# A change to a kernel

A Trainium2 kernel in raw Bass. Each change is traced through the code before it is run; then its result is given, and at the end why.

## The inputs

From the reference program:

~~~python
D_MODEL = 1024
BATCH = 1
SEQ = 2048
DEPTH = 1
N_MIXERS = 4
EPS = 1e-6
Q_BLOCK = 128
CHUNK = 64
ML_HEADS = 8
ML_DV = D_MODEL // ML_HEADS
ML_DQK = D_MODEL // (2 * ML_HEADS)
SB_HEADS = 16
SB_DH = D_MODEL // SB_HEADS
FX_HEADS = 16
FX_DH = D_MODEL // FX_HEADS
GLA_HEADS = 4
GLA_DK = D_MODEL // (2 * GLA_HEADS)
GLA_DV = D_MODEL // GLA_HEADS
GLA_RANK = 16
GLA_TAU = 16.0
D_FF = ((8 * D_MODEL + 3 * 256 - 1) // (3 * 256)) * 256
ML_IN = 2 * ML_HEADS * ML_DQK + 2 * ML_HEADS * ML_DV + 2 * ML_HEADS
SB_IN = 3 * SB_HEADS * SB_DH
FX_IN = 4 * FX_HEADS * FX_DH + FX_HEADS
GLA_IN = 2 * GLA_HEADS * GLA_DK + 2 * GLA_HEADS * GLA_DV + GLA_RANK
kernel_name = 'hybrid_mlstm_stickbreak_fox_gla_trunk'
_drawn_inputs = setup_inputs
def setup_inputs(seed: int = 0) -> dict:
    key = jax.random.key(seed)
    keys = jax.random.split(key, 26)
    f32 = jnp.float32
    def nrm(i, shape, scale):
        return jax.random.normal(keys[i], shape, f32) * scale
    n_ml = len(range(0, DEPTH, N_MIXERS))
    n_sb = len(range(1, DEPTH, N_MIXERS))
    n_fx = len(range(2, DEPTH, N_MIXERS))
    n_gla = len(range(3, DEPTH, N_MIXERS))
    d = D_MODEL
    ml_b_if = jnp.concatenate([
        jnp.broadcast_to(nrm(10, (n_ml, ML_HEADS), 0.1), (n_ml, ML_HEADS)),
        jnp.linspace(3.0, 6.0, ML_HEADS, dtype=f32)[None, :] + nrm(11, (n_ml, ML_HEADS), 0.1)], axis=-1)
    return {
        'x': nrm(0, (BATCH, SEQ, d), 1.0),
        'mix_norm_g': 1.0 + nrm(1, (DEPTH, d), 0.05),
        'ffn_norm_g': 1.0 + nrm(2, (DEPTH, d), 0.05),
        'ffn_w_gate': nrm(3, (DEPTH, d, D_FF), d ** -0.5),
        'ffn_w_up': nrm(4, (DEPTH, d, D_FF), d ** -0.5),
        'ffn_w_down': nrm(5, (DEPTH, D_FF, d), D_FF ** -0.5),
        'ml_w_in': nrm(6, (n_ml, d, ML_IN), d ** -0.5),
        'ml_b_if': ml_b_if,
        'ml_norm_g': 1.0 + nrm(7, (n_ml, ML_HEADS * ML_DV), 0.05),
        'ml_w_out': nrm(8, (n_ml, ML_HEADS * ML_DV, d), (ML_HEADS * ML_DV) ** -0.5),
        'sb_w_in': nrm(9, (n_sb, d, SB_IN), d ** -0.5),
        'sb_w_out': nrm(12, (n_sb, SB_HEADS * SB_DH, d), (SB_HEADS * SB_DH) ** -0.5),
        'fx_w_in': nrm(13, (n_fx, d, FX_IN), d ** -0.5),
        'fx_b_f': jnp.linspace(2.0, 5.0, FX_HEADS, dtype=f32)[None, :] + nrm(14, (n_fx, FX_HEADS), 0.1),
        'fx_q_norm_g': 1.0 + nrm(15, (n_fx, FX_DH), 0.05),
        'fx_k_norm_g': 1.0 + nrm(16, (n_fx, FX_DH), 0.05),
        'fx_w_out': nrm(17, (n_fx, FX_HEADS * FX_DH, d), (FX_HEADS * FX_DH) ** -0.5),
        'gla_w_in': nrm(18, (n_gla, d, GLA_IN), d ** -0.5),
        'gla_w_gate_up': nrm(19, (n_gla, GLA_RANK, GLA_HEADS * GLA_DK), GLA_RANK ** -0.5),
        'gla_b_gate': nrm(20, (n_gla, GLA_HEADS * GLA_DK), 0.1),
        'gla_norm_g': 1.0 + nrm(21, (n_gla, GLA_HEADS * GLA_DV), 0.05),
        'gla_w_out': nrm(22, (n_gla, GLA_HEADS * GLA_DV, d), (GLA_HEADS * GLA_DV) ** -0.5),
    }
def setup_inputs(seed=0):
    import zlib
    import numpy as np
    out = dict(_drawn_inputs(seed))
    spreads = {}
    factors = {}
    for name, (base, spread) in spreads.items():
        noise = np.random.default_rng([zlib.crc32(name.encode()), seed]).standard_normal(out[name].shape)
        drawn = base * np.exp(spread * noise) if base else spread * noise
        out[name] = jnp.asarray(drawn.astype(out[name].dtype))
    for name, factor in factors.items():
        out[name] = (out[name] * factor).astype(out[name].dtype)
    return out
~~~

## The kernel

This version passes the check below. Parts that the changes do not touch are left out, as marked.

~~~python
from contextlib import ExitStack
import concourse.bass as bass
from concourse import mybir
F32 = mybir.dt.float32
F32R = mybir.dt.float32r
BF16 = mybir.dt.bfloat16
ALU = mybir.AluOpType
ACT = mybir.ActivationFunctionType
AX_X = mybir.AxisListType.X
P = 128
D = 1024
SEQ = 2048
HEADS = 8
# ... lines 14 to 18 left out
HALVES = 2
TOK = SEQ // HALVES
TILES = TOK // P
NB = 512
TBS = TOK // NB
VW = DV + 1
BLOCKS = 24
GROUPS = FF // (2 * P)
# ... lines 27 to 31 left out
PG = BLOCKS // 2
PU = 7 * PG
# ... lines 34 to 38 left out
OP_UNITS = 16
# ... lines 40 to 58 left out
def down_load_of(kind, n):
    return next(i for i, (k, a, b, _) in enumerate(DOWN_LOADS) if k == kind and a <= n < b)
def unit_at(g, q):
    if g < 2:
        return 2 * g + q if q < 2 else 4 + g if q == 2 else 3 + 4 * g + q
    if g == PG - 1 and q > 4:
        return 7 * g + 11 - q
    return 7 * g + q
def unit_of(n):
    return next((g, q) for g in range(PG) for q in range(7) if unit_at(g, q) == n)
def act_at(h, g, i):
    n = (2 * i - 1 + g if i < 3 else 2 + 2 * g + i) if g < 2 else 4 * g + i
    return h * 4 * PG + n
def dve_at(h, g, i):
    n = (g + 1 if i == 1 else 2 * g + i + 1) if g < 2 else 3 * g + i
    return h * 3 * PG + n
def sum_at(h, g, i):
    n = (2 * g + i if i < 3 else 2 * i - 1 + g) if g < 2 else 4 * g + i
    return h * 4 * PG + n
OUT_ORDER = ([(0, 0), (1, 0)] + [pair for c in range(3, 8) for pair in ((c - 3, 1), (c - 1, 0))]
             + [(5, 1), (6, 1), (7, 0), (7, 1)])
def out_at(h, c, jj):
    return h * 16 + OUT_ORDER.index((c, jj)) + 1
def made_of(i, part=0):
    return i if i < 4 else 4 + 3 * (i - 4) + part
def mlstm_layer(nc, x, mix_norm_g, ffn_norm_g, w_gate, w_up, w_down, w_in, b_if, norm_g, w_out, out):
# ... lines 85 to 91 left out
    with ExitStack() as ctx:
# ... lines 93 to 96 left out
        def region(nbytes):
            at = top[0]
            top[0] += -(-nbytes // 32) * 32
            return at
        def place(name, at, shape, dt):
            return nc.alloc_sbuf_tensor_at(name, shape, dt, offset=at)
# ... lines 103 to 107 left out
        KB = 1024
        r_u = region(64 * KB)
        r_v = region(TILES * HEADS * VW * 4)
        r_q = region(32 * KB + 512)
        r_a = region(16 * KB)
        r_b = region(16 * KB)
        r_c = region(28 * KB + HEADS * VW * 4)
        u_hi = place("u_hi", r_u, [P, TBS, KD, NB], F32R)
        u_lo = place("u_lo", r_u + 32 * KB, [P, TBS, KD, NB], F32R)
        t23_op = place("t23_op", r_c, [P, 2, 2, 4, NB], F32R)
        t4_op = place("t4_op", r_v, [P, 4, 2, 4, P], F32R)
        x_at = [r_q + 16 * KB, r_a, r_a + 4 * KB, r_a + 8 * KB, r_q + 20 * KB, r_q + 24 * KB, r_q + 28 * KB,
                r_v + 28 * KB]
        x_in = [place(f"x_in{i}", at, [P, D], F32) for i, at in enumerate(x_at)]
        gain1 = place("gain1", r_q + 12 * KB, [P, D], F32)
        t_rows0 = [place(f"t_rows0_{i}", r_u + (16 + 2 * i) * KB, [P, NB], F32) for i in range(3)]
        raw_first = place("raw_first", r_c + 24 * KB, [P, KD, 2 * P], F32)
        pring_at = [r_a + 12 * KB, r_q + 8 * KB, r_b + 8 * KB, r_q, r_q + 4 * KB, r_q + 12 * KB]
        pring = [place(f"pring{i}", at, [P, 2, NB], F32R) for i, at in enumerate(pring_at)]
        raw = [place(f"raw{s}", at, [P, KD, 2 * P], F32) for s, at in enumerate((r_b, r_v + 16 * KB))]
        pkept = [[place(f"pkept{s}_{i}", r_q + at * KB, [P, NB], F32) for i, at in enumerate(ats)]
                 for s, ats in enumerate(((20, 22, 16, 18), (24, 26, 28, 30)))]
        if_w = place("if_w", r_b + 12 * KB, [P, KD, P], F32R)
        cols = place("cols", r_a + 8 * KB, [P, TOK], F32)
        t0, t1, t2, t3 = [place(f"t{i}", r_v + (24 + 2 * i) * KB, [HEADS, NB], F32) for i in range(4)]
        t4 = place("t4", r_b + 12 * KB, [HEADS, NB], F32)
        qkc = [place(f"qkc{s}", at, [P, 8, P], F32) for s, at in enumerate((r_c, r_c + 20 * KB))]
# ... lines 135 to 137 left out
        wq = [place(f"wq{s}", r_a + (4 + 2 * s) * KB, [P, 4, P], F32) for s in range(2)]
        dmat = place("dmat", r_c + 12 * KB, [P, HEADS, P], F32)
        hrow = place("hrow", r_c + 16 * KB, [P, HEADS, DV], F32)
        kw = place("kw", r_c + 24 * KB, [P, HEADS, DQK], F32)
        qw = place("qw", r_c + 26 * KB, [P, 4, P], F32)
        num = place("num", r_c + 28 * KB, [P, HEADS, VW], F32)
        hg_at = [r_q, r_q + 8 * KB, r_q + 24 * KB + 512]
        hg_hi = [place(f"hg_hi{s}", at, [P, KD, P], F32R) for s, at in enumerate(hg_at)]
# ... lines 146 to 152 stand in the diff
        raw_f = [[place(f"raw_f{f}{s}", (r_b if f == 0 else r_q + 24 * KB) + 4 * KB * s, [P, KD, P], F32)
                  for s in range(2)] for f in range(2)]
        ring_at = [r_b + 8 * KB, r_b + 12 * KB, r_a + 12 * KB, r_q, r_q + 4 * KB, r_q + 8 * KB, r_q + 12 * KB]
        ring = [place(f"ring{i}", at, [P, 2, NB], F32R) for i, at in enumerate(ring_at)]
        kept_at = [[r_v + (16 + 2 * i) * KB for i in range(7)],
                   [r_q + (16 + 2 * i) * KB for i in range(4)] + [r_a + 2 * KB * i for i in range(3)]]
        kept = [[place(f"kept{b}_{i}", at, [P, NB], F32) for i, at in enumerate(kept_at[b])] for b in range(2)]
        g_in = [place(f"g_in{i}", r_b + 2 * KB * i, [P, NB], F32) for i in range(4)]
        def blocks(name, *runs):
            ats = [at + 2 * KB * i for at, n in runs for i in range(n)]
            return [place(f"{name}_{n}", at, [P, NB], F32) for n, at in enumerate(ats)]
# ... lines 164 to 168 left out
        colt = small("colt", [P, TILES, 72])
        ident = small("ident", [P, P])
        mask = small("mask", [P, P])
        negb = [place("negb0", r_a, [P, HEADS, P], F32), small("negb1", [P, HEADS, P])]
        not_first = small("not_first", [HEADS, NB], BF16)
# ... lines 174 to 177 left out
        m_prev = small("m_prev", [HEADS, TILES])
        nm_end = small("nm_end", [HEADS, TILES])
# ... lines 180 to 185 left out
        t2_home = [place(f"t2_home{p}", r_v + 4 * p * KB, [P, NB], F32) for p in range(1, 4)]
        t2_first = [t_rows0[1]] + [place(f"t2_first{i}", r_u + at * KB, [P, NB], F32) for i, at in
                                   enumerate((22, 48, 50))]
        t2_second = [place(f"t2_second{i}", r_q + (16 + 2 * i) * KB, [P, NB], F32) for i in range(4)]
        ps = ctx.enter_context(nc.psum_tensor("ps", [P, 8, NB], F32))
        ops_hbm = nc.dram_tensor("ops_hbm", [HALVES, 7, GROUPS, P, NB], F32, kind="Internal").ap()
        h_hbm = nc.dram_tensor("h_hbm", [SEQ // P, P, D], F32, kind="Internal").ap()
        rows_hbm = nc.dram_tensor("rows_hbm", [HALVES, 2, TILES, HEADS * P], F32, kind="Internal").ap()
        proj_hbm = nc.dram_tensor("proj_hbm", [HALVES, 3, TILES, P, 8, P], F32, kind="Internal").ap()
# ... lines 195 to 203 left out
        negb_loaded = [sem(f"negb_loaded{s}") for s in range(2)]
# ... lines 205 to 215 left out
        h_stored = [sem(f"h_stored{i}") for i in range(TILES)]
# ... lines 217 to 242 left out
        p_fed = sem("p_fed")
# ... lines 244 to 259 left out
        num_kept = sem("num_kept")
        state_done = sem("state_done")
# ... lines 262 to 273 left out
        wolo_done = sem("wolo_done")
# ... lines 275 to 352 left out
        def t_rows(stage, p):
# ... lines 354 to 358 left out
            return early[:, 0:NB], t2r[:, :], early[:, NB:D]
# ... lines 360 to 379 left out
        def _(sp):
# ... lines 381 to 384 left out
            def load_x(h, i):
                slot, _ = x_slot(h, i)
                sp.dma_start(x_in[slot][:, :], x_rows[h * TILES + i]).then_inc(x_loaded[slot], 16)
            def load_gain1():
                sp.dma_start(gain1[:, :], mix_norm_g[0:1, :].partition_broadcast(P)).then_inc(gain_loaded, 16)
# ... lines 390 to 395 left out
            def store_last(h):
                for a, i in enumerate(range(4, TILES)):
                    sp.wait_ge(added, past(h * 16 + 12 + a + 1))
                    sp.dma_start(out_rows[h * TILES + i, :, 0:NB], res[:, i, 0:NB]).then_inc(last_stored, 16)
            for h in range(HALVES):
# ... lines 401 to 419 left out
                    sp.wait_ge(out_stored, h * 96)
                load_raw(1)
                for g in range(2, PG):
                    sp.wait_ge(p_lo_done, h * PU + unit_at(g - 2, 6) + 1)
                    load_raw(g)
                def load_qkc(c):
                    if c >= 2:
                        sp.wait_ge(qw_done, h * 8 + c - 1)
# ... lines 428 to 441 stand in the diff
                            .then_inc(wq_loaded[s], 16)
                def load_vtc(c):
                    if c >= 1:
                        sp.wait_ge(v_turned, h * 8 + c)
                    sp.dma_start(vtc[:, :, :], proj_hbm[h, 1, c]).then_inc(vtc_loaded, 16)
                def load_og(c):
                    if c >= 2:
                        sp.wait_ge(hglo_done, h * 8 + c - 1)
                    sp.dma_start(og[c % 2][:, :, :], proj_hbm[h, 2, c]).then_inc(og_loaded[c % 2], 16)
                def load_wo(jj, s):
                    if jj:
                        sp.wait_ge(wolo_done, h * 16 + 4 * s + 4)
                    sp.dma_start(wo_raw[s][:, :, :], w_out_k[:, 4 * s:4 * s + 4, NB * jj:NB * jj + NB])\
# ... lines 455 to 462 stand in the diff
                sp.wait_ge(p_stored[1], h * 368 + 256)
                sp.wait_ge(p_fed, h * PU + unit_at(11, 1) + 1)
# ... lines 465 to 491 stand in the diff
                load_feed(0, 0, 0)
                load_feed(0, 0, 1)
                sp.wait_ge(outp_done, out_at(h, 5, 1))
                load_feed(0, 1, 0)
                load_feed(0, 1, 1)
                with sp.Fori(1, GROUPS) as n:
                    for f in range(2):
# ... lines 499 to 501 left out
                def load_down(i):
                    kind, a, b, _ = DOWN_LOADS[i]
                    cols_ = slice(NB, 2 * NB) if kind[2] == "2" else slice(0, NB)
# ... lines 505 to 512 left out
                for i, (_, _, _, after) in enumerate(DOWN_LOADS):
# ... lines 514 to 523 left out
                for e in range(4, NE):
# ... lines 525 to 529 left out
                    for i, at in LOAD_AT.items():
                        if at == e:
# ... lines 532 to 548 left out
        def _(pool):
# ... lines 550 to 563 left out
            def sum_t3(stage, p):
                late = rows_of(stage, 4 + p)
                pool.wait_ge(t_made, stage * 8 + 2 * p + 1)
                nc.gpsimd.tensor_tensor(late[:, 0:NB], late[:, NB:D], late[:, 0:NB], ALU.subtract)\
                    .then_inc(t_made_pool, 1)
            def sum_t4(stage, p):
# ... lines 570 to 572 left out
                nc.gpsimd.tensor_tensor(t4r, early[:, NB:D], t2r, ALU.subtract).then_inc(t_made_pool, 1)
# ... lines 574 to 576 left out
            for h in range(HALVES):
                st = 2 * h
                if h:
                    pool.wait_ge(p_lo_done, h * PU + 2)
# ... lines 581 to 600 left out
                def store_block(g, k):
# ... lines 602 to 604 left out
                    pool.dma_start(proj_hbm[h, kind, 4 * t:4 * t + 4, :, j, :].rearrange("c p n -> p c n"),
                                   pkept[g % 2][k][:, :].rearrange("p (c n) -> p c n", n=P))\
                        .then_inc(p_last_stored if (g, k) == (PG - 1, 1) else p_stored[g % 2], 16)
                def store_rows(t):
                    for kind, tile in ((0, t4), (1, t2)):
                        if kind == 0:
                            pool.wait_ge(gate_dve, (2 * h + t) * 12 + 10)
                        else:
                            pool.wait_ge(gate_act, (2 * h + t) * 5 + 4)
                        pool.sem_inc(pool_passed, 1)
# ... lines 615 to 620 stand in the diff
                        .then_inc(res_loaded[q], 16)
                for g in range(PG):
                    if g in O_GROUPS:
                        done = h * 16 + 4 * (g - 8)
                        pool.wait_ge(o_gated, done + 1)
                        store_block(g, 0)
                        if g == PG - 1:
                            pool.wait_ge(p_stored[0], h * 384 + 384)
# ... lines 629 to 631 left out
                        for i, k in enumerate((1, 3) if g < PG - 1 else (3, 1)):
                            if g == PG - 1 and k == 1:
                                pool.wait_ge(p_stored[1], h * 368 + 368)
                                nc.gpsimd.memset(v1[1][:, :, DV:VW], 1.0).then_inc(ones_set, 1)
                                pool.wait_ge(p_fed, h * PU + PU - 1)
                                load_res(0)
# ... lines 638 to 647 left out
                        store_block(g, 3)
                    if g in (1, 4):
                        store_rows(0 if g == 1 else 1)
                pool.wait_ge(p_fed, h * PU + PU)
                def store_h(i):
                    pool.wait_ge(res_added, out_at(h, i, 1))
                    pool.sem_inc(pool_passed, 1)
                    pool.dma_start(h_hbm[h * TILES + i], res[:, i, :]).then_inc(h_stored[i], 16)
# ... lines 656 to 664 stand in the diff
                sum_late(st + 1, 1)
                sum_late(st + 1, 2)
                store_h(7)
                sum_late(st + 1, 3)
                def store_group(n, b, is_second=False):
                    base = h * (14 * GROUPS) + n * 14
                    for kind, kept_in, after in (("P1", 1, 3), ("P4", 5, 6), ("P5", 2, 10), ("P6", 0, 11), ("P7", 4, 12),
                                                 ("P2", 6, 13), ("P3", 3, 14)):
# ... lines 673 to 679 left out
                for q in range(4):
                    pool.wait_ge(drained, past(h * NE + RES_AT[q]))
                    pool.sem_inc(pool_passed, 1)
                    pool.dma_start(res[:, 2 * q:2 * q + 2, :],
                                   h_hbm[bass.ds(h * TILES + 2 * q, 2)].rearrange("t p d -> p t d"))\
                        .then_inc(res_loaded[q], 16)
                def store_out(first, half, after, rows=2):
                    cols_ = slice(half * NB, half * NB + NB)
                    for a, i in enumerate(range(first, first + 4, rows)):
                        pool.wait_ge(added, past(h * 16 + after + a + 1))
                        pool.sem_inc(pool_passed, 1)
                        pool.dma_start(out_rows[bass.ds(h * TILES + i, rows), :, cols_].rearrange("t p d -> p t d"),
# ... lines 692 to 698 left out
        def _(act):
# ... lines 700 to 707 left out
            def norm1_sum(h, i):
                slot, count = x_slot(h, i)
                act.wait_ge(x_loaded[slot], count)
                n = 2 * h * TILES + i
# ... lines 712 to 717 left out
            def proj_hi(h, n):
# ... lines 719 to 725 left out
                if n >= PRING:
                    act.wait_ge(p_fed, h * PU + n - PRING + 1)
# ... lines 728 to 733 left out
            for h in range(HALVES):
# ... lines 735 to 740 left out
                def gate_part(t, step):
                    g, a = (2 * h + t) * 12, (2 * h + t) * 5
                    now = slice(t * NB, t * NB + NB)
# ... lines 744 to 761 left out
                def keep_unit(g, q):
                    k = pkept[g % 2]
                    x_bank, v_bank = 2 * (g % 3), 2 * (g % 3) + 1
                    if q in (0, 2, 3, 6):
                        act.wait_ge(p_fed, h * PU + unit_at(g, q) + 1)
# ... lines 767 to 804 left out
                else:
# ... lines 806 to 812 left out
                    act.wait_ge(p_lo_done, h * PU + 4)
# ... lines 814 to 826 left out
                act.wait_ge(xn_done, st * TILES + TILES)
# ... lines 828 to 839 left out
                def sigmoid(g, i, k):
                    step = h * 28 + 7 * (g - 8) + 2 * i - (1 if g == PG - 1 and i == 3 else 0)
# ... lines 842 to 846 left out
                        nc.scalar.activation(tile, tile, ACT.Ln, bias=1.0).then_inc(o_step, 1)
                        act.wait_ge(o_step, step + 2)
                    else:
                        act.wait_ge(p_act, act_at(h, g, 4))
                        nc.scalar.activation(tile, tile, ACT.Ln, bias=1.0).then_inc(o_step, 1)
                        act.wait_ge(o_step, step + 1)
                    nc.scalar.activation(tile, tile, ACT.Exp, scale=-1.0).then_inc(o_gated, 1)
                def split_out(jj, k):
# ... lines 855 to 860 stand in the diff
                    act.wait_ge(v_turned, h * 8 + c + 1)
                    if c == 0:
                        act.wait_ge(p_stored[0], h * 384 + 384)
                    elif c == 1:
                        act.wait_ge(p_stored[1], h * 368 + 368)
                    else:
                        act.wait_ge(n_done, h * 8 + c - 1)
                    nc.scalar.copy(v1[c % 2][:, :, 0:DV], banks(v_bank(c), 2)
                                   .rearrange("p (k t) -> p k t", k=HEADS)).then_inc(v_kept, 1)
                def decay_matrix(c, first=0, last_=HEADS):
                    act.wait_ge(darg_done, h * 8 + c + 1)
                    for i in range(first, last_):
                        nc.scalar.activation(dmat[:, i, :], negb[c % 2][:, i, :], ACT.Exp, bias=colt[:, c, i:i + 1])\
                            .then_inc(dmat_done, 1)
                for n in range(2, PU):
                    g, q = unit_of(n)
                    if (g, q) == (PG - 1, 5):
                        continue
                    if n == 5:
                        keep_unit(*unit_of(6))
                    if n > 6:
                        keep_unit(g, q)
# ... lines 883 to 905 stand in the diff
                        if g < PG - 1 and q == 5:
                            sigmoid(g, 1, 2)
                        if g < PG - 1 and q == 6:
                            sigmoid(g, 2, 1)
                            sigmoid(g, 3, 3)
                    if n == GATE_NEXT_ACT:
                        gate_part(1, 0)
                    for t in range(2):
# ... lines 914 to 916 left out
                def head_rstd(c):
                    act.wait_ge(post_step, h * 88 + c * 11 + 7)
                    nc.scalar.activation(hv[:, 6, :], hv[:, 5, :], ACT.Ln).then_inc(hln_done, 1)
                    act.wait_ge(hln_done, h * 8 + c + 1)
                    nc.scalar.activation(hv[:, 7, :], hv[:, 6, :], ACT.Exp, scale=-0.5).then_inc(hrs_done, 1)
                def keep_num(c):
                    act.wait_ge(n_done, h * 8 + c + 1)
                    if c:
# ... lines 925 to 931 stand in the diff
                    if c:
                        act.wait_ge(h_turned, h * 8 + c)
                    nc.scalar.activation(hrow[:, :, :], num[:, :, 0:DV], ACT.Square).then_inc(sq_done, 1)
                def hg_high(c):
                    act.wait_ge(hg_done, h * 8 + c + 1)
                    if c == 2:
                        act.wait_ge(p_last_stored, h * 16 + 16)
                    if c >= 3:
                        act.wait_ge(outp_done, out_at(h, c - 3, 1))
                    nc.scalar.copy(hg_hi[c % 3][:, :, :], og[c % 2][:, :, :]).then_inc(hghi_done, 1)
                def norm2_sum(i):
                    n = (st + 1) * TILES + i
                    act.wait_ge(res_added, out_at(h, i, 1))
                    if i >= 2:
                        act.wait_ge(xn_done, n - 1)
                    norm_sum(n, res[:, i, :], junk[:, :])
# ... lines 948 to 960 stand in the diff
                    squares(c)
                    if c == 0:
                        decay_matrix(1, 0, 4)
                    if c + 1 < TILES:
                        keep_v(c + 1)
                    head_rstd(c)
# ... lines 967 to 974 stand in the diff
                        act.wait_ge(raw_f_loaded[0][s], h * (16 * GROUPS) + n * 16 + 16)
                    elif q >= 12:
                        act.wait_ge(raw_f_loaded[1][s], h * (16 * GROUPS) + n * 16 + 16)
                    else:
                        act.wait_ge(w_summed, h * (8 * GROUPS) + n * 8 + {4: 2, 5: 4, 6: 2, 7: 4, 8: 7, 9: 8, 10: 8,
                                                                          11: 8}[q])
                    if q >= RING or not (isinstance(n, int) and n == 0):
# ... lines 982 to 1030 left out
                def feed_kept(n, q, b, is_second):
                    x0 = 2 if b == 0 else 4
                    at = h * (14 * GROUPS) + n * 14
# ... lines 1034 to 1049 left out
                    if q == 3:
                        act.wait_ge(kept_dve, at + 1)
# ... lines 1052 to 1057 left out
                    if q == 9:
                        act.wait_ge(kept_dve, at + 4)
                        nc.scalar.activation(kept[b][4][:, :], kept[b][4][:, :], ACT.Silu).then_inc(kept_act, 1)
                    if q == 11:
                        act.wait_ge(kept_dve, at + 7)
# ... lines 1063 to 1088 left out
        def _(dve):
# ... lines 1090 to 1106 left out
            def norm1_rows(h, i):
# ... lines 1108 to 1111 left out
                norm_rows(2 * h * TILES + i, x[:, :], gain1[:, :], x[:, :])
            def sum_early(stage, p):
                early, late = rows_of(stage, p), rows_of(stage, 4 + p)
                t1r, t2r, _ = t_rows(stage, p)
                dve.wait_ge(xn_done, stage * TILES + 4 + p + 1)
                if stage % 2 or p:
                    dve.wait_ge(turned, stage * OP_UNITS + p + 1)
                nc.vector.tensor_tensor(t1r, late[:, 0:NB], early[:, 0:NB], ALU.subtract).then_inc(t_made, 1)
                dve.wait_ge(t_made, stage * 8 + 2 * p + 1)
                nc.vector.tensor_tensor(t2r, late[:, NB:D], t1r, ALU.subtract).then_inc(t_made, 1)
# ... lines 1122 to 1125 left out
            def proj_lo(h, n):
                g, q = unit_of(n)
                dve.wait_ge(p_hi_done, h * PU + n + 1)
# ... lines 1129 to 1134 left out
            def proj_sums(h, g, step):
                w = raw[g % 2]
                lower, upper, first, second = slice(0, 4), slice(4, 8), slice(0, P), slice(P, 2 * P)
                if step == 0:
# ... lines 1139 to 1141 left out
                    if g >= 2:
                        dve.wait_ge(p_lo_done, h * PU + unit_at(g, 0) + 1)
# ... lines 1144 to 1146 left out
                if step == 1:
                    if g >= 2:
                        dve.wait_ge(p_lo_done, h * PU + unit_at(g, 1) + 1)
# ... lines 1150 to 1152 left out
                if step == 2:
                    dve.wait_ge(p_lo_done, h * PU + unit_at(g, 3) + 1)
                    nc.vector.tensor_tensor(w[:, lower, second], w[:, upper, second], w[:, lower, first], ALU.subtract)\
                        .then_inc(p_summed, 1)
            def add_product(h, i):
# ... lines 1158 to 1160 left out
                for j in range(4) if i == 6 else (0, 2):
# ... lines 1162 to 1168 left out
                    rows = res[:, first + j:first + j + n, half * NB:half * NB + NB]
                    nc.vector.tensor_tensor(rows, ps[:, bank + j:bank + j + n, :], rows, ALU.add).then_inc(added, 1)
            start_at_one(dve, ea_lo_done, e_lo_done, added)
            for h in range(HALVES):
# ... lines 1173 to 1182 left out
                def gate_part(t, step):
                    g, a = (2 * h + t) * 12, (2 * h + t) * 5
                    now = slice(t * NB, t * NB + NB)
# ... lines 1186 to 1223 left out
                    if step == 6:
# ... lines 1225 to 1230 left out
                        nc.vector.tensor_copy(m_end[:, 0:1], t3[:, NB - 1:NB])
# ... lines 1232 to 1241 left out
                def add_unit(g, q):
                    k = pkept[g % 2]
                    x_bank, v_bank = 2 * (g % 3), 2 * (g % 3) + 1
                    kept_, bank, after = {1: (0, v_bank, 1), 4: (2, x_bank, 3), 5: (1, v_bank, 2)}[q]
                    dve.wait_ge(p_fed, h * PU + unit_at(g, q) + 1)
                    dve.wait_ge(p_act, act_at(h, g, after))
                    nc.vector.tensor_tensor(k[kept_][:, :], banks(bank), k[kept_][:, :], ALU.add).then_inc(p_dve, 1)
                if h == 0:
# ... lines 1250 to 1270 left out
                    add_unit(0, 1)
# ... lines 1272 to 1278 left out
                    add_unit(1, 1)
                    proj_sums(0, 1, 0)
                    op_lo(0, 9)
                else:
# ... lines 1283 to 1290 left out
                    add_unit(0, 1)
# ... lines 1292 to 1294 left out
                    add_unit(1, 1)
# ... lines 1296 to 1314 left out
                def split_out(jj, k):
                    dve.wait_ge(wohi_done, h * 16 + 8 * jj + k + 1)
                    nc.vector.scalar_tensor_tensor(out=wo[jj][1][:, k, :], in0=wo_raw[k // 4][:, k % 4, :],
                                                   scalar=head_g[:, k:k + 1], in1=wo[jj][0][:, k, :].bitcast(F32),
                                                   op0=ALU.mult, op1=ALU.subtract).then_inc(wolo_done, 1)
                def mask_rows(c):
                    dve.wait_ge(negb_loaded[c % 2], h * 64 + 16 * (c // 2) + 16)
                    nc.vector.tensor_tensor(negb[c % 2][:, :, :], negb[c % 2][:, :, :],
                                            mask[:, :].unsqueeze(1).broadcast_to([P, HEADS, P]), ALU.add)\
                        .then_inc(darg_done, 1)
                for n in range(2, PU):
                    g, q = unit_of(n)
                    if n >= 6 and q in (1, 4, 5) and (g, q) != (PG - 1, 5):
                        add_unit(g, q)
                    if n + PRING < PU:
# ... lines 1330 to 1332 left out
                            proj_sums(h, g, 0)
                        if q == 1:
                            proj_sums(h, g, 1)
                        if q == 3:
                            proj_sums(h, g, 2)
                    if n in GATE_NEXT_DVE:
                        gate_part(1, GATE_NEXT_DVE.index(n))
                    for t in range(2):
# ... lines 1341 to 1356 stand in the diff
                                              ps[:, 6:8, :].rearrange("p b (c n) -> p (b c) n", n=P)[:, :, 0:72])\
                            .then_inc(colt_kept, 1)
                def weigh_queries(c):
                    dve.wait_ge(wq_loaded[c % 2], h * 128 + 32 * (c // 2) + 32)
                    dve.wait_ge(qkc_loaded[c % 2], h * 64 + 16 * (c // 2) + 16)
                    nc.vector.tensor_tensor(qw[:, :, :], wq[c % 2][:, :, :], qkc[c % 2][:, 0:4, :], ALU.mult)\
                        .then_inc(qw_done, 1)
                def weigh_keys(c):
# ... lines 1365 to 1374 left out
                def gate_heads(c):
                    dve.wait_ge(h_turned, h * 8 + c + 1)
                    dve.wait_ge(og_loaded[c % 2], h * 64 + 16 * (c // 2) + 16)
                    nc.vector.tensor_tensor(og[c % 2][:, :, :], banks(4, 2).rearrange("p (k t) -> p k t", k=KD),
                                            og[c % 2][:, :, :], ALU.mult).then_inc(hg_done, 1)
# ... lines 1380 to 1383 left out
                def update_state(c):
                    dve.wait_ge(n_done, h * 8 + c + 1)
                    for g in range(4):
                        nc.vector.scalar_tensor_tensor(out=state[:, g, :], in0=state[:, g, :],
                                                       scalar=wq[c % 2][:, g, P - 1:P],
                                                       in1=ps[:, 2 + g // 2, (g % 2) * VW:(g % 2) * VW + VW],
                                                       op0=ALU.mult, op1=ALU.add).then_inc(state_done, 1)
# ... lines 1391 to 1425 left out
                def add_out(c, jj):
                    dve.wait_ge(res_loaded[c // 2], h * 32 + 16)
                    dve.wait_ge(outp_done, out_at(h, c, jj))
                    now = slice(jj * NB, jj * NB + NB)
                    nc.vector.tensor_tensor(res[:, c, now], banks(jj), res[:, c, now], ALU.add).then_inc(res_added, 1)
                def norm2_rows(i):
                    if i == 0:
                        dve.wait_ge(gain_loaded, h * 32 + 32)
                        dve.sem_inc(dve_passed, 1)
                    if i < 6:
                        dve.wait_ge(h_stored[i], h * 16 + 16)
                    norm_rows((st + 1) * TILES + i, res[:, i, :], gain2[:, :], rows_of(st + 1, i)[:, :] if i >= 6
                              else res[:, i, :])
                for c in range(TILES):
# ... lines 1440 to 1472 stand in the diff
                    f0, f1 = raw_f[0][s], raw_f[1][s]
                    lower, upper = slice(0, 4), slice(4, 8)
                    at = h * (8 * GROUPS) + n * 8
                    if q in (2, 3):
                        dve.wait_ge(raw_f_loaded[1][s], h * (16 * GROUPS) + n * 16 + 16)
                        nc.vector.tensor_tensor(f1[:, lower, :], f1[:, lower, :], f1[:, upper, :], ALU.add)\
                            .then_inc(w_summed, 1)
                        dve.wait_ge(w_lo_done, h * NF + n * 14 + (s + 1))
                        dve.wait_ge(w_summed, at + 2 * s + 1)
                        nc.vector.tensor_tensor(f0[:, lower, :], f1[:, lower, :], f0[:, lower, :], ALU.subtract)\
                            .then_inc(w_summed, 1)
                    if q in (4, 5):
                        dve.wait_ge(w_lo_done, h * NF + n * 14 + (s + 3))
                        dve.wait_ge(w_summed, at + 2 * s + 2)
# ... lines 1487 to 1504 left out
                gate_heads(7)
# ... lines 1506 to 1568 left out
                def feed_added(n, q, b):
# ... lines 1570 to 1572 left out
                    at = h * (14 * GROUPS) + n * 14
# ... lines 1574 to 1578 left out
                    def times(up, gate, after_act, after):
                        dve.wait_ge(kept_act, act_at + after_act)
                        dve.wait_ge(kept_dve, at + after)
# ... lines 1582 to 1594 left out
                    if q == 11:
                        into(3, v0 + 1, 5)
                        times(3, 2, 9, 8)
                        dve.wait_ge(kept_dve, at + 9)
                        nc.vector.tensor_tensor(k[2][:, :], k[3][:, :], k[5][:, :], ALU.add).then_inc(kept_dve, 1)
                        dve.wait_ge(kept_dve, at + 10)
                        nc.vector.tensor_tensor(k[0][:, :], k[2][:, :], k[1][:, :], ALU.subtract).then_inc(kept_dve, 1)
                        dve.wait_ge(kept_dve, at + 11)
                        nc.vector.tensor_tensor(k[4][:, :], k[5][:, :], k[0][:, :], ALU.subtract).then_inc(kept_dve, 1)
                    if q == 13:
                        dve.wait_ge(kept_act, act_at + 10)
                        nc.vector.tensor_tensor(k[6][:, :], banks(x0 + 1), k[6][:, :], ALU.mult).then_inc(kept_dve, 1)
                        dve.wait_ge(kept_dve, at + 13)
# ... lines 1608 to 1635 left out
        def _(pe):
            def three_passes(out_, steps, first=True, last_=True):
                n = len(steps)
                for k, (wh, wl, mh, ml) in enumerate(steps):
# ... lines 1640 to 1647 left out
            def turn_unit(stage, n):
                bank = unit_bank(stage, n)
                at = stage * OP_UNITS
                if n >= 6 or (stage == 0 and n >= 2):
                    pe.wait_ge(op_lo_done, at + n - 1)
                elif n >= 4:
                    pe.wait_ge(op_lo_done, at + n - 2)
                elif stage % 2 and n == 3:
                    pe.wait_ge(op_lo_done, at + 1)
                elif stage == 2 and n >= 2:
                    pe.wait_ge(op_lo_done, at + n - 1)
                if n < 4:
                    pe.wait_ge(xn_done, stage * TILES + n + 1)
                    rows = rows_of(stage, n)
                    turn_four(rows[:, 0:NB], bank)
                    turn_four(rows[:, NB:D], bank + 1).then_inc(turned, 1)
# ... lines 1664 to 1668 left out
                if part == "A":
                    pe.wait_ge(t_made, made + 1)
                    turn_four(t1r, bank)
                    last = turn_four(rows[:, NB:D], bank + 1)
                elif part == "B":
# ... lines 1674 to 1676 left out
                    last = turn_four(rows[:, 0:NB], bank + 1)
# ... lines 1678 to 1691 left out
            for h in range(HALVES):
                st = 2 * h
                def project(n, k0=0, k1=4):
# ... lines 1695 to 1697 left out
                    if k0 == 0:
                        pe.wait_ge(p_lo_done, h * PU + n + 1)
# ... lines 1700 to 1723 left out
                    if k1 == 4:
                        last.then_inc(p_fed, 1)
                def gates(t, first=0, last_=24):
# ... lines 1727 to 1732 left out
                    for i, (k, m) in list(enumerate(steps))[first:last_]:
# ... lines 1734 to 1802 left out
                def turn_keys(c):
                    if c:
                        pe.wait_ge(state_done, h * 32 + c * 4)
# ... lines 1806 to 1822 left out
                def first_chunk_beside():
# ... lines 1824 to 1826 left out
                    pe.wait_ge(p_act, act_at(h, PG - 2, 4))
                    pe.wait_ge(p_dve, dve_at(h, PG - 2, 3))
                    turn_keys(0)
                for n in range(6, PU - 2):
                    if n == unit_at(0, 6):
                        pe.wait_ge(op_lo_done, st * OP_UNITS + OP_UNITS)
                    project(n)
                    if n == PU - 3:
                        first_chunk_beside()
                    if n == COLT_AT:
                        pe.wait_ge(gate_act, (2 * h + 2) * 5)
                        pe.wait_ge(gate_dve, (2 * h + 2) * 12)
                        for c in range(TILES):
# ... lines 1840 to 1872 left out
                def out_tile(c, jj, k0, k1):
                    if k0 == 0:
                        pe.wait_ge(hglo_done, h * 8 + c + 1)
                        if c:
                            pe.wait_ge(res_added, out_at(h, c - 1, jj))
                    pe.wait_ge(wolo_done, h * 16 + 8 * jj + (4 if k1 <= 4 else 8))
                    last = three_passes(banks(jj), [(hg_hi[c % 3][:, k, :], hg_lo[c % 3][:, k, :], wo[jj][0][:, k, :],
                                                     wo[jj][1][:, k, :]) for k in range(k0, k1)], k0 == 0, k1 == KD)
                    if k1 == KD:
                        last.then_inc(outp_done, 1)
                project(PU - 2, 0, 2)
                scores(0)
                project(PU - 2, 2, 4)
                state_sums(0)
                outputs(0)
                project(PU - 1, 0, 2)
                turn_keys(1)
                turn_v(1)
                project(PU - 1, 2, 4)
                scores(1)
                pe.wait_ge(p_act, h * 4 * PG + 4 * PG)
                pe.wait_ge(p_dve, h * 3 * PG + 3 * PG)
                for c in range(1, TILES):
# ... lines 1896 to 1906 left out
                    if c + 1 < TILES:
# ... lines 1908 to 1911 left out
                pe.wait_ge(state_done, h * 32 + 32)
# ... lines 1913 to 1923 left out
                def feed(n, q, b, k0=0, k1=4):
# ... lines 1925 to 1929 left out
                    at = h * (14 * GROUPS) + n * 14
                    if kind == "P6":
                        pe.wait_ge(kept_act, act_at + 1 + s)
                    if kind == "P5":
                        pe.wait_ge(kept_dve, at + 1 + s)
# ... lines 1935 to 1938 left out
                    if kind == "P4":
                        pe.wait_ge(kept_dve, at + 4 + s)
# ... lines 1941 to 2008 left out
def kernel(**inputs):
# ... lines 2010 to 2019 left out
    for i, (shape, dtype) in enumerate(_OUTS):
# ... lines 2021 to 2026 left out
~~~

## The check

Each version is built for the chip and then run in the instruction-level simulator with its race detector on. The run must end, and the outputs must be finite and agree with the reference within bounds. A version can fail by a data race, a semaphore race, a deadlock, NaN or inf, wrong values, a read of memory that it has not written, or a refusal by the build. The simulator fills memory that was never written with NaN and refuses most reads of bytes that still belong to an earlier tile. The race detector takes semaphore waits and drains, with what follows from them, as order. Queue order serves between TensorE's matmuls and transposes, except in the row-tile case below; on another engine it does not order a compute instruction's write after an earlier compute instruction's read, whatever the distance. It also counts as data races, when nothing orders them, two engines on one PSUM bank and 32-partition quadrant, reads included; two matmuls from different row tiles of one tiling mode into one bank and quadrant; and two Pool instructions in which different Q7 cores both read or both write the same 16 partitions, the cores being counted from each operand's start partition. A wait on an engine's compute instruction covers its earlier compute instructions. Most reads of SBUF or PSUM bytes last written under another tensor's name are refused, padding included.

## Change 1, to the kernel above

~~~diff
--- before.py
+++ after.py
@@ -146,7 +146,7 @@
         hg_lo = [place(f"hg_lo{s}", at + 4 * KB, [P, KD, P], F32R) for s, at in enumerate(hg_at)]
         wo = [[place(f"wo{jj}_{part}", r_u + 16 * KB * jj + 32 * KB * part, [P, KD, NB], F32R) for part in range(2)]
               for jj in range(2)]
-        wo_raw = [place(f"wo_raw{s}", r_b + 8 * KB * s, [P, 4, NB], F32) for s in range(2)]
+        wo_raw = [place(f"wo_raw{s}", at, [P, 4, NB], F32) for s, at in enumerate((r_b, r_v + 24 * KB))]
         res = place("res", r_v, [P, TILES, D], F32)
         gain2 = place("gain2", r_a + 8 * KB, [P, D], F32)
         xn2 = [place(f"xn2_{s}", r_a + 4 * KB * s, [P, D], F32) for s in range(2)]
@@ -428,14 +428,17 @@
                         sp.wait_ge(s_done, h * 8 + c - 1)
                         sp.wait_ge(k_turned, h * 8 + c - 1)
                     sp.dma_start(qkc[c % 2][:, :, :], proj_hbm[h, 0, c]).then_inc(qkc_loaded[c % 2], 16)
-                def load_rows(c):
+                def load_negb(c):
                     s = c % 2
                     if c >= 2:
                         sp.wait_ge(dmat_done, h * 64 + 8 * (c - 1))
+                    sp.dma_start(negb[s][:, :, :].rearrange("p i t -> p (i t)"),
+                                 rows_hbm[h, 0, c:c + 1, :].partition_broadcast(P)).then_inc(negb_loaded[s], 16)
+                def load_wq(c):
+                    s = c % 2
+                    if c >= 2:
                         sp.wait_ge(qw_done, h * 8 + c - 1)
                         sp.wait_ge(state_done, h * 32 + 4 * (c - 1))
-                    sp.dma_start(negb[s][:, :, :].rearrange("p i t -> p (i t)"),
-                                 rows_hbm[h, 0, c:c + 1, :].partition_broadcast(P)).then_inc(negb_loaded[s], 16)
                     for a in range(2):
                         rows = rows_hbm[h, 1, c, :].rearrange("(g a n) -> a g n", a=2, n=P)
                         sp.dma_start(wq[s][64 * a:64 * a + 64, :, :], rows[a].partition_broadcast(64))\
@@ -455,8 +458,10 @@
                         .then_inc(wo_loaded[s], 16)
                 sp.wait_ge(turned, st * OP_UNITS + OP_UNITS)
                 sp.wait_ge(rows_stored, h * 64 + 64)
-                load_rows(0)
-                load_rows(1)
+                for c in range(2):
+                    load_negb(c)
+                    load_wq(c)
+                load_wo(0, 1)
                 sp.wait_ge(p_lo_done, h * PU + unit_at(10, 6) + 1)
                 load_wo(0, 0)
                 sp.wait_ge(p_stored[0], h * 384 + 256)
@@ -465,27 +470,32 @@
                 load_vtc(0)
                 sp.wait_ge(p_fed, h * PU + unit_at(11, 2) + 1)
                 load_qkc(0)
-                sp.wait_ge(p_fed, h * PU + unit_at(11, 3) + 1)
-                load_wo(0, 1)
+                load_wo(1, 0)
                 sp.wait_ge(p_fed, h * PU + unit_at(11, 4) + 1)
                 load_qkc(1)
                 load_vtc(1)
+                load_wo(1, 1)
+                load_qkc(2)
+                load_negb(2)
                 sp.wait_ge(p_stored[0], h * 384 + 384)
                 sp.wait_ge(p_stored[1], h * 368 + 368)
                 load_og(0)
                 load_vtc(2)
-                load_qkc(2)
-                load_rows(2)
+                load_wq(2)
                 load_og(1)
-                load_wo(1, 0)
+                load_qkc(3)
+                load_negb(3)
+                load_og(2)
+                load_vtc(3)
+                load_wq(3)
                 sp.wait_ge(colt_turned, h + 1)
                 sp.dma_start(gain2[:, :], ffn_norm_g[0:1, :].partition_broadcast(P)).then_inc(gain_loaded, 16)
-                load_wo(1, 1)
-                load_og(2)
+                load_og(3)
                 sp.wait_ge(p_last_stored, h * 16 + 16)
-                for c in range(3, TILES):
+                for c in range(4, TILES):
                     load_qkc(c)
-                    load_rows(c)
+                    load_negb(c)
+                    load_wq(c)
                     load_vtc(c)
                     load_og(c)
                 sp.wait_ge(wolo_done, h * 16 + 16)
@@ -615,6 +625,8 @@
                         pool.dma_start(rows_hbm[h, kind, 4 * t:4 * t + 4, :].rearrange("c (p n) -> p c n", n=P),
                                        tile[:, :].rearrange("p (c n) -> p c n", n=P)).then_inc(rows_stored, 16)
                 def load_res(q):
+                    if q == 3:
+                        pool.wait_ge(wolo_done, h * 16 + 16)
                     pool.sem_inc(pool_passed, 1)
                     pool.dma_start(res[:, 2 * q:2 * q + 2, :],
                                    x_rows[bass.ds(h * TILES + 2 * q, 2)].rearrange("t p d -> p t d"))\
@@ -656,9 +668,9 @@
                 for c in range(TILES):
                     if c >= 3:
                         store_h(c - 3)
-                    if 1 <= c < 4:
+                    if 2 <= c < 5:
                         pool.wait_ge(num_kept, h * 16 + c * 2 + 2)
-                        load_res(c)
+                        load_res(c - 1)
                 store_h(5)
                 sum_late(st + 1, 0)
                 store_h(6)
@@ -855,6 +867,7 @@
                     s = k // 4
                     if k % 4 == 0:
                         act.wait_ge(wo_loaded[s], h * 32 + 16 * (jj + 1))
+                        act.wait_ge(p_fed, h * PU + unit_at(PG - 1, (0, 1, 3, 5)[2 * jj + s]) + 1)
                     nc.scalar.activation(wo[jj][0][:, k, :], wo_raw[s][:, k % 4, :], ACT.Copy,
                                          scale=head_g[:, k:k + 1]).then_inc(wohi_done, 1)
                 def keep_v(c):
@@ -883,23 +896,24 @@
                     if n + PRING < PU:
                         proj_hi(h, n + PRING)
                     if g == PG - 1:
+                        if q == 1:
+                            for k in range(4):
+                                split_out(0, k)
                         if q == 2:
-                            split_out(0, 0)
-                            split_out(0, 1)
+                            split_out(0, 4)
+                            split_out(0, 5)
                         if q == 3:
-                            split_out(0, 2)
-                            split_out(0, 3)
+                            split_out(0, 6)
+                            split_out(0, 7)
                         if q == 4:
                             act.wait_ge(colt_kept, h + 1)
                             keep_v(0)
                             decay_matrix(0)
                             sigmoid(g, 1, 2)
-                            split_out(0, 4)
-                            split_out(0, 5)
+                            split_out(1, 0)
+                            split_out(1, 1)
                         if q == 6:
                             sigmoid(g, 2, 3)
-                            split_out(0, 6)
-                            split_out(0, 7)
                     if g in O_GROUPS:
                         if q == 2:
                             sigmoid(g, 0, 0)
@@ -925,7 +939,6 @@
                         act.wait_ge(h_done, h * 8 + c)
                     nc.scalar.copy(num[:, :, :].rearrange("p (g a) n -> p a g n", a=2)[:, :, 0:3, :],
                                    ps[:, 6:8, 0:3 * VW].rearrange("p a (g n) -> p a g n", g=3)).then_inc(num_kept, 1)
-                    act.wait_ge(state_done, h * 32 + c * 4 + 4)
                     nc.scalar.copy(num[:, 6:8, :], ps[:, 2:4, 2 * VW:3 * VW]).then_inc(num_kept, 1)
                 def squares(c):
                     act.wait_ge(num_kept, h * 16 + c * 2 + 2)
@@ -948,13 +961,14 @@
                 for c in range(TILES):
                     if c > 1:
                         decay_matrix(c)
+                    if c == 2:
+                        split_out(1, 4)
+                        split_out(1, 5)
                     if c:
                         hg_high(c - 1)
                     if c == 1:
-                        act.wait_ge(p_fed, h * PU + PU)
-                    if c == 2:
-                        split_out(1, 4)
-                        split_out(1, 5)
+                        split_out(1, 2)
+                        split_out(1, 3)
                     if c >= 3:
                         norm2_sum(c - 3)
                     keep_num(c)
@@ -967,8 +981,9 @@
                     if c == 0:
                         decay_matrix(1, 4, HEADS)
                         sigmoid(PG - 1, 3, 1)
-                    for k in ((), range(0, 4), range(6, 8))[c] if c < 3 else ():
-                        split_out(1, k)
+                    if c == 2:
+                        split_out(1, 6)
+                        split_out(1, 7)
                 def feed_hi(n, q):
                     s, slot = q % 2, q % RING
                     if q < 4:
@@ -1341,16 +1356,18 @@
                         for step in range(2, 9):
                             if n == GATE_DVE[step] + GATE_NEXT * t:
                                 gate_part(t, step)
-                    if n == unit_at(PG - 1, 0):
+                    if n == unit_at(PG - 2, 6):
                         mask_rows(0)
-                    if n == unit_at(PG - 1, 2):
                         mask_rows(1)
+                    if n == unit_at(PG - 1, 1):
+                        for k in range(4):
+                            split_out(0, k)
                     if n == unit_at(PG - 1, 3):
-                        split_out(0, 0)
-                        split_out(0, 1)
+                        split_out(0, 4)
+                        split_out(0, 5)
                     if n == unit_at(PG - 1, 4):
-                        split_out(0, 2)
-                        split_out(0, 3)
+                        split_out(0, 6)
+                        split_out(0, 7)
                     if n == COLT_AT + 2:
                         dve.wait_ge(colt_turned, h + 1)
                         nc.vector.tensor_copy(colt[:, :, :],
@@ -1440,33 +1457,39 @@
                     if c != 1:
                         weigh_queries(c)
                     weigh_keys(c)
+                    if c == 1:
+                        weigh_queries(c)
                     weigh_scores(c)
+                    if c == 0:
+                        split_out(1, 0)
+                        split_out(1, 1)
+                    if c:
+                        gate_heads(c - 1)
+                    if c == 1:
+                        mask_rows(2)
                     if c == 2:
                         split_out(1, 3)
-                    if c == 0:
-                        for k in range(4, 8):
-                            split_out(0, k)
-                    if c:
-                        gate_heads(c - 1)
                     if c >= 3:
                         add_out(c - 3, 1)
                     if c:
                         hg_low(c - 1)
-                        if c + 1 < TILES:
-                            mask_rows(c + 1)
+                    if 2 <= c < TILES - 1:
+                        mask_rows(c + 1)
                     update_state(c)
                     head_scale_a(c)
                     if c == 0:
-                        weigh_queries(1)
+                        add_unit(PG - 1, 5)
+                    if c == 1:
+                        split_out(1, 2)
+                    if c == 2:
+                        split_out(1, 4)
                     head_scale_b(c)
-                    if c == 0:
-                        add_unit(PG - 1, 5)
                     if c >= 3:
                         norm2_rows(c - 3)
                     if c:
                         add_out(c - 1, 0)
-                    if c in (1, 2):
-                        for k in range(4 * c - 4, 4 * c - (c == 1)):
+                    if c == 2:
+                        for k in range(5, 8):
                             split_out(1, k)
                 def feed_sums(n, q):
                     s = q % 2
~~~

### Trace

1. Hunks in diff order.
- a. `wo_raw[1]` moves from `r_b + 8 KB` to `r_v + 24 KB`, 8 KiB.
- b. `load_rows` splits into `load_negb` (`dmat_done`) and `load_wq` (`qw_done`, `state_done`).
- c. SP: `load_wo(0, 1)` moves up, directly behind the rows loads.
- d. SP: `load_wo(1, 0)`, `load_wo(1, 1)`, `load_qkc(2)`, `load_negb(2)` move earlier; chunk 3 is unrolled; the loop starts at 4.
- e. Pool: `load_res(3)` waits `wolo_done >= h*16+16`.
- f. Pool: `load_res(1..3)` issue at c = 2..4.
- g. ACT `split_out` gains a `p_fed` wait at `k % 4 == 0`.
- h. ACT: `split_out(0, 0..7)` at q = 1..3 of the last group, `(1, 0..1)` at q = 4.
- i. ACT `keep_num` loses `act.wait_ge(state_done, h * 32 + c * 4 + 4)`; touches `ps[:, 2:4]`.
- j. ACT chunk loop: `split_out(1, 2..5)` moved; `act.wait_ge(p_fed, h * PU + PU)` removed.
- k. DVE: `mask_rows(0..1)` and `split_out(0, ·)` earlier.
- l. DVE chunk loop: `weigh_queries(1)`, `split_out(1, ·)`, `mask_rows(2)`, `add_unit(PG - 1, 5)` reordered.

2. Hunk i, the two accesses. ACT's second copy reads `ps[:, 2:4, 2 * VW:3 * VW]`: banks 2 and 3, columns 258 to 386 with VW = 129, all 128 partitions. DVE's `update_state(c)` reads `ps[:, 2 + g // 2, (g % 2) * VW:...]` for g = 0..3: bank 2 for g = 0, 1 and bank 3 for g = 2, 3, columns 0 to 257, all partitions. The columns are disjoint; banks and quadrants are the same. The check counts two engines on one bank and quadrant as a race, reads included. The Trainium skill, page "PSUM — Partial Sum Buffer", states that a ScalarE read and a VectorE read of one bank and quadrant collide even on disjoint columns.

3. Does another wait put ACT's copy after `update_state(c)`? Take h = 0, c = 0. `keep_num(0)` waits `n_done >= 1` and nothing else, since `if c` skips `h_done`. `update_state(0)` waits `n_done >= 1` too. Both engines are released by the same increment. For c ≥ 1, `h_done >= h*8 + c` is the count of chunk c−1's work, which says nothing of `state_done` 4c+1..4c+4. Earlier ACT waits in trip 0: `decay_matrix`, `hg_high`, `split_out` and `norm2_sum` are all skipped at c = 0. Before the loop ACT waited on `colt_kept`, `darg_done >= 1`, `v_turned`, `p_fed`, `wo_loaded`. `wo_loaded[0] >= 32` follows `wolo_done >= 4`, a DVE count from the projection loop, ahead of `update_state(0)`. None reaches `state_done >= 4`.

4. Does a wait put `update_state(c)` after ACT's copy, `num_kept >= 2c + 2`? Its only wait is `n_done`. The DVE instructions ahead of it in trip 0 are `weigh_queries(0)`, `weigh_keys(0)`, `weigh_scores(0)`, `split_out(1, 0)` and `split_out(1, 1)`. The last two wait `wohi_done >= 9` and `>= 10`, which ACT raises at q = 4 of the last group, before `keep_num(0)` in its stream. The bodies of `weigh_keys` and `weigh_scores` are left out. In the passing version a wait there on `num_kept >= 2c + 2` would have closed a cycle with the removed `state_done` wait, because they precede `update_state(c)`; such a wait cannot be present. The diff adds no `num_kept` wait on DVE. In trips 1 to 7 the picture repeats: `gate_heads(c - 1)`, `add_out(c - 3, 1)`, `mask_rows(c + 1)` wait on PE or DMA counts that ACT's `keep_num(c)` does not precede. The two reads of banks 2 and 3 are unordered in every chunk, first at h = 0, c = 0.

5. Could a deadlock come before chunk 0's `n_done`? `unit_at(11, q)` gives 77..81 for q = 0..4, 83 for q = 5, 82 for q = 6; PU = 84. The new `p_fed` waits are 78, 79, 81, 84. SP's `load_wo(1, 0)` waits `wolo_done >= 4`: DVE `split_out(0, 3)` at n = 78 needs ACT's at n = 78, which needs `load_wo(0, 0)` and `p_fed >= 78`; none lies behind this point of SP. `load_wo(1, 1)` waits `wolo_done >= 8`: DVE at n = 81, ACT at n = 79, 80, needing `wo_loaded[1] >= 16` and `p_fed >= 79`. It is met without later SP work. `load_qkc(0)`, `load_vtc(0)`, negb and wq for chunk 0 are all issued ahead of these waits. PE's `outputs(0)` comes after `project(82)`, and ACT's `split_out(1, 0)` at n = 81 waits only on `load_wo(1, 0)` and `p_fed >= 81`. Chunk 0 is reached.

6. Counts on `wohi_done` and `wolo_done`. ACT issues (0,0..7), (1,0), (1,1), then (1,2), (1,3) at c = 1, (1,4), (1,5) and (1,6), (1,7) at c = 2: index order, 16 in all. DVE issues (0,0..7), (1,0), (1,1) at c = 0, (1,2) at c = 1, (1,3), (1,4), (1,5..7) at c = 2. The order matches `8 * jj + k + 1`. `darg_done` still rises as 0, 1, 2 (c = 1), then 3..7 (c = 2..6), eight per half.

7. Later SP waits. `load_qkc(2)` waits `qw_done`, `s_done`, `k_turned >= 1`, and `load_negb(2)` waits `dmat_done >= 8`; chunk 0 supplies these. `load_qkc(3)` waits `qw_done >= 2`, from `weigh_queries(1)`, needing `wq[1]` and `qkc[1]`, both already issued. `load_og(2)` waits `hglo_done >= 1`, after `load_og(0)`. `gain2` loads before `norm2_rows(0)` at c = 3 and needs only chunk 0 to 2 work ahead of it. No cycle shows in the printed lines.

8. Hunks a, c: `wo_raw[1]` covers `r_v + 24..32 KB`, the bytes of `t0..t3`, the upper half of `raw[1]` (`r_v + 16..24 KB` only, 8·256·4 = 8 KiB, so no overlap) and `x_in[7]`. SP issues the load after `rows_stored >= h*64 + 64`, which follows `gate_dve >= base + 10` and `gate_act >= base + 4` for t = 1. The gate steps 11, 12 and ACT step 5 are left out, so whether they still touch `t0..t3` is not shown. `res[:, 6:8, :]` is the same 8 KiB; `load_res(3)` waits `wolo_done >= 16`, the last DVE read of `wo_raw[1]`, which itself follows ACT's read through `wohi_done`. That closes the reuse.

9. Hunks g, j: `wo[0][·][:, 0:4]` overwrites `u_hi`/`u_lo` bytes 0..8 KB after `p_fed >= 78`, k = 4..7 after 79, `wo[1]` after 81 and 84. Which operand bytes units 78 to 83 read is in left-out lines of `project`. The removed `p_fed >= PU` wait guarded `split_out(1, ·)`, and its value reappears for (1, 4). `res_loaded` counts per q are unchanged; `add_out(2, 0)` at c = 3 needs `load_res(1)`, issued after `num_kept >= 6`, chunk 2.

10. Weighing. Steps 2 to 4 give a fault that holds on every schedule: ACT's read and DVE's reads of PSUM banks 2 and 3 have no order once the `state_done` wait is gone, and step 5 shows the point is reached. The open items in steps 8 and 9 rest on unprinted lines and would be races as well. The forecast is a data race, a PSUM bank conflict at chunk 0 of the first half.

Verdict before the run: it fails with a data race (chance of passing: 4 in 100).

### Result

The version failed with a data race.

~~~text
PsumBankConflict: PSUM bank conflict (core 0): Activation READ(ps) and the earlier DVE READ(ps) both use PSUM bank 2, partitions 0-31, and nothing orders them: the earlier instruction is DVE instruction #274 and engine Activation is only synchronized with DVE instructions through #270.
Prior Instruction I-6059 : DVE TensorScalarPtr out=[dt.float32@state_192_set+129:[[516, 128], [1, 129]]] in=[dt.float32@state_192_set+129:[[516, 128], [1, 129]], dt.float32@wq0_96_set+255:[[512, 128], [1, 1]], dt.float32@ps_set+1153:[[4096, 128], [1, 129]]] op0=AluOpType.mult reverse0=False op1=AluOpType.add reverse1=False apply_transpose=False is_tensor_scalar_addr=False is_scalar_tensor_tensor=True is_tensor_tensor_scan=False negate_second_output=False  update:S[state_done]++1
Current Instruction I-2605 : ACT TensorCopy out=[dt.float32@num_102_set+774:[[1032, 128], [1, 258]]] in=[dt.float32@ps_set+1282:[[4096, 128], [512, 2], [1, 129]]]  update:S[num_kept]++1
~~~

## Trying a fix

Steps 2 to 4 found this. `ps_set+1153` is `update_state`'s g = 1 read in bank 2; `ps_set+1282` is `keep_num`'s second copy. Activation knows DVE only through #270, not #274. The removed `state_done` wait must return in front of that copy.

~~~diff
--- before.py
+++ after.py
@@ -940,4 +940,5 @@
                     nc.scalar.copy(num[:, :, :].rearrange("p (g a) n -> p a g n", a=2)[:, :, 0:3, :],
                                    ps[:, 6:8, 0:3 * VW].rearrange("p a (g n) -> p a g n", g=3)).then_inc(num_kept, 1)
+                    act.wait_ge(state_done, h * 32 + c * 4 + 4)
                     nc.scalar.copy(num[:, 6:8, :], ps[:, 2:4, 2 * VW:3 * VW]).then_inc(num_kept, 1)
                 def squares(c):
~~~

`state_done` at 4c + 4 in each half follows all four bank reads, so the copy comes after them in every chunk. No printed cycle results: the `wohi_done` and `hghi_done` counts that DVE needs before `update_state(c)` are raised before `keep_num(c)`. The main risk is a hidden race over the moved `wo_raw[1]`, on the bytes of `t0` to `t3`, or over the earlier overwrites of `u_hi` and `u_lo`, which rest on left-out lines. A pass is more likely than not. Chance of passing: 80 in 100.

The patched version passed the check.

The pass confirms that the restored `state_done` wait cures the fault. The feared race over `wo_raw[1]`, `u_hi` and `u_lo` did not show; the hunks behind it were not tested alone, nor was the patched version run on a chip. The patch gives up hunk i, and with it any start of the second copy ahead of `update_state(c)`. A `num_kept` wait in front of `update_state(c)` could order the pair the other way.

## Why change 1 failed

The rule comes from the check and from the Trainium skill, page "PSUM — Partial Sum Buffer": two engines on one bank and quadrant collide, reads included, even on disjoint columns. Before the change, the `state_done` wait in `keep_num` protected these reads.

A run on the chip would go wrong when the reads overlap: the page reports `PSUM_COLLISION` and wrong data for colliding readers (not run).

The trace in hindsight. The forecast before the first run was right; steps 2, 3 and 4 decided it and hold. In step 8 the list of covered bytes names the upper half of `raw[1]`, which its own bracket rightly takes back, since `raw[1]` ends at `r_v + 24 KB`. Step 4 treated the left-out bodies of `weigh_keys` and `weigh_scores` by a cycle argument; the message agrees with it. Steps 5 and 7 rested partly on left-out PE lines. Steps 8 and 9 left open the reuse of `t0..t3` by `wo_raw[1]` and the writes of `wo` over `u_hi` and `u_lo`, and step 10 said that these would be races as well. The patched version keeps both, and the check accepts it.

To carry over. When a wait is removed ahead of an engine's read or write of PSUM, list the other engines' accesses to the same bank and quadrant, reads and disjoint columns included. A shared wait on the same producer does not order the two readers.
